# A change to a kernel

A Trainium2 kernel in raw Bass. Each change is traced through the code before it is run; then its result is given, and at the end why.

## The inputs

From the reference program:

~~~python
D_MODEL = 1024
BATCH = 1
SEQ = 1024
DEPTH = 1
CHUNK = 64
HEAD_DIM = 64
EPS = 1e-6
ROPE_THETA = 10000.0
A_HEADS = 4
A_LEFT_CHUNKS = 8
A_BAND = (A_LEFT_CHUNKS + 1) * CHUNK
REL_CLIP = 128
B_HEADS = 4
IDX_HEADS = 4
IDX_DIM = 64
TOPK_MAX = 256
Q_BLOCK = 128
C_WIDTH = 512
C_BLOCKS = 8
C_BLOCK_DIM = C_WIDTH // C_BLOCKS
C_CONV = 4
LRU_C = 8.0
N_BRANCH = 3
A_WIDTH = A_HEADS * HEAD_DIM
B_WIDTH = B_HEADS * HEAD_DIM
MIX_WIDTH = A_WIDTH + B_WIDTH + C_WIDTH
D_FF = -(-8 * D_MODEL // (3 * 256)) * 256
IN_SPLITS = (A_WIDTH, A_WIDTH, A_WIDTH,
             B_WIDTH, B_WIDTH, B_WIDTH,
             IDX_HEADS * IDX_DIM, IDX_DIM, IDX_HEADS,
             C_WIDTH, C_WIDTH,
             N_BRANCH * D_MODEL)
D_IN = sum(IN_SPLITS)
DEPTH_2 = 2
GRID_W = 64
CTX_LEN = 256
NEG = -1e30
ROPE_DIM = 64
A_HEADS_2 = 8
A_KV_HEADS = 2
A_HEAD_DIM = ROPE_DIM
A_WINDOW = 128
B_HEAD_DIM = ROPE_DIM
C_HEADS = 4
C_Q_RANK = 256
C_KV_RANK = 128
C_NOPE_DIM = 128
C_ROPE_DIM = ROPE_DIM
def setup_inputs(seed=0):
    out = dict(first_inputs(seed))
    for name, value in second_inputs(seed + 1).items():
        if name != "x":
            out[name + "_2"] = value
    return out
def setup_inputs(seed=0):
    import zlib
    import numpy as np
    out = dict(_drawn_inputs(seed))
    spreads = {}
    factors = {'g_mix': 4.74,
     'qk_gain_a': 8.0,
     'rel_bias': 8.0,
     'qk_gain_b': 8.0,
     'g_idx_k': 8.0,
     'conv_b': 2.806,
     'lru_ba': 8.0,
     'lru_bx': 8.0,
     'b_gate': 8.0,
     'g_ffn': 3.933,
     'ev_norm_g_2': 8.0,
     'ev_b_ada_2': 3.501,
     'ev_a_sink_2': 8.0,
     'ev_b_lambda_2': 8.0,
     'ev_b_subln_g_2': 8.0,
     'od_norm_g_2': 8.0,
     'od_b_ada_2': 5.267,
     'od_c_q_norm_g_2': 8.0,
     'od_c_kv_norm_g_2': 8.0,
     'od_d_rpb_2': 64.0,
     'final_norm_g_2': 9.018}
    for name, (base, spread) in spreads.items():
        noise = np.random.default_rng([zlib.crc32(name.encode()), seed]).standard_normal(out[name].shape)
        drawn = base * np.exp(spread * noise) if base else spread * noise
        out[name] = jnp.asarray(drawn.astype(out[name].dtype))
    for name, factor in factors.items():
        out[name] = (out[name] * factor).astype(out[name].dtype)
    return out
~~~

## The kernel

This version passes the check below. Parts that the changes do not touch are left out, as marked.

~~~python
import numpy as np
import concourse.bass as bass
from concourse import mybir
F = mybir.dt.float32
R = mybir.dt.float32r
ACT = mybir.ActivationFunctionType
ALU = mybir.AluOpType
AX = mybir.AxisListType
P = 128
T = 1024
TC = 1280
EPS = 1e-6
NEG = -1e30
OUT_OF_RANGE = -3.0e38
TAKEN = -3.3e38
FFN_GROUPS = [4, 4, 4, 4, 3, 3]
CH1 = [(0, 512), (512, 512)]
CH2 = [(0, 512), (512, 512), (1024, 256)]
def weight_tiles():
    tiles = [("iq0", 8, 128), ("iq1", 8, 128), ("ikw", 8, 68)]
    for j in range(4):
        tiles += [(f"cx{j}", 8, 128), (f"cy{j}", 8, 128)]
# ... lines 23 to 63 left out
def weight_offsets():
    at, out = 0, {}
    for name, kt, m in weight_tiles():
        out[name] = (at, kt, m)
        at += P * kt * m
    return out, at
VECS = [("g_mix", 8), ("aq_g", 1), ("ak_g", 1), ("bq_g", 1), ("bk_g", 1), ("ik_g", 1), ("conv_w", 16),
# ... lines 71 to 73 left out
CONSTS = [("ident", 128), ("o1024", 128), ("o64", 128), ("o256", 128), ("o128", 128), ("swap32", 128),
          ("swap16", 128), ("win", 384), ("col", 64)]
def offsets(table):
    at, out = 0, {}
    for name, n in table:
        out[name] = (at, n)
        at += n
    return out, at
class Tok:
    def __init__(self, sem, value=None):
        self.sem, self.value, self.wanted = sem, value, False
class Slot:
    def __init__(self, sem):
        self.sem, self.count = sem, 0
class Queue:
    def __init__(self, sem):
        self.sem, self.items, self.last = sem, [], None
    def wait(self, *toks):
        for t in toks:
            if isinstance(t, (list, tuple)):
                self.wait(*t)
            elif t is not None:
                t.wanted = True
                self.items.append((None, t))
    def op(self, fn, *waits):
        self.wait(*waits)
        t = Tok(self.sem)
        self.items.append((fn, t))
        self.last = t
        return t
    def dma(self, out, in_, slot, *waits):
        self.wait(*waits)
        slot.count += 16
        t = Tok(slot.sem, slot.count)
        self.items.append((lambda e: e.dma_start(out, in_), t))
        return t
    def number(self):
        n = 0
        for fn, t in self.items:
            if fn is not None and t.sem is self.sem and t.wanted:
                n += 1
                t.value = n
# ... lines 116 to 129 left out
    def __init__(self, nc):
        self.nc, self.at, self.n, self.marks = nc, (nc.sbuf_base + 63) // 64 * 64, 0, []
    def __call__(self, shape, dt=F):
        size = 4
        for s in shape[1:]:
            size *= s
        t = self.nc.alloc_sbuf_tensor_at(f"m{self.n}", list(shape), dt, offset=self.at)
        self.n += 1
        self.at += (size + 63) // 64 * 64
        assert self.at <= self.nc.sbuf_usable_end, (self.at, self.nc.sbuf_usable_end)
        return t
    def __enter__(self):
        self.marks.append(self.at)
        return self
    def __exit__(self, *a):
        self.at = self.marks.pop()
    def over(self, at):
        self.marks.append(self.at)
        self.at = at
        return _Over(self)
class _Over:
    def __init__(self, mem):
        self.mem = mem
    def __enter__(self):
        return self.mem
    def __exit__(self, *a):
        self.mem.at = self.mem.marks.pop()
def build(nc, w, vec_d, cst_d, tab_d, xT, ctxT, biasA, biasD, lruw, out):
    W_AT, _ = weight_offsets()
    V_AT, NVEC = offsets(VECS)
    C_AT, NCST = offsets(CONSTS)
    sems = {}
    def sem(name):
        sems[name] = nc.alloc_semaphore(name)
        return sems[name]
    PE, A, V, G, SP = (Queue(sem(f"s_{n}")) for n in ("pe", "act", "dve", "pool", "sp"))
# ... lines 166 to 169 left out
    PS = nc.alloc_psum_tensor("PS", [P, 4096], F)
    x1_d = nc.dram_tensor("x1_scratch", [8, P, T], F, kind="Internal").ap()
    y_d = nc.dram_tensor("y_scratch", [8, P, TC], F, kind="Internal").ap()
    g_d = nc.dram_tensor("g_scratch", [24, P, T], F, kind="Internal").ap()
    def move(out_ap, in_ap, *waits, q=None):
        q = q or G
        pool = free_slots if q is G else hw_slots
        s = pool[0]
        pool.append(pool.pop(0))
        if s.count:
            q.wait(Tok(s.sem, s.count))
        t = q.dma(out_ap, in_ap, s, *waits)
        pending.append(t)
        return t
    def barrier():
        lasts = [q.last for q in (PE, A, V, G) if q.last is not None]
        for q in (PE, A, V, G):
            q.wait(*[t for t in lasts if t is not q.last], *pending)
        pending.clear()
    bank_free = [[] for _ in range(8)]
    turn, fill_turn = [0], [0]
    def bank(b):
        return PS[:, 512 * b:512 * b + 512]
    def take(first=0, n=6):
        b = first + turn[0] % n
        turn[0] += 1
        PE.wait(*bank_free[b])
        return b
    def fill_bank(banks):
        if not banks:
            return take()
        b = banks[fill_turn[0] % len(banks)]
        fill_turn[0] += 1
        PE.wait(*bank_free[b])
        return b
    h_at = mem.at
    Hh = mem([P, 8, TC], R)
    Hl = mem([P, 8, TC], R)
    NRAW, NSPL = 2, 2
# ... lines 209 to 214 left out
    tabs = mem([P, 2, T])
# ... lines 216 to 219 left out
    nsink = mem([P, 8])
    def vc(name, i=0, n=1):
        a = V_AT[name][0] + i
        return vec[:, a:a + n]
    def cc(name, r=P, n=None):
        a, m = C_AT[name]
        return cst[0:r, a:a + (n or m)]
# ... lines 227 to 233 left out
    def w_load(upto):
        while st["load"] < min(upto, len(order)):
            i = st["load"]
            name, kt, m = order[i]
            s = i % NRAW
            at = W_AT[name][0]
            loaded[i] = SP.dma(raw[s][:, 0:kt * m],
                               w[at:at + P * kt * m].rearrange("(p c) -> p c", p=P), raw_slot[s], *raw_free[s])
            st["load"] += 1
# ... lines 243 to 260 left out
        _, kt, m = order[i]
# ... lines 262 to 266 left out
            def release(tok):
                raw_free[r] = [tok]
            return (lambda k: raw[r][:, k * m:(k + 1) * m]), kt, release
        s, toks = parts[i]
        PE.wait(*toks)
        def release(tok):
            spl_free[s] = [tok]
        return (lambda k: (whi[s][:, k * m:(k + 1) * m], wlo[s][:, k * m:(k + 1) * m])), kt, release
    def mm3(o, L, Rr, start, stop):
        PE.op(lambda e: e.matmul(o, L[0], Rr[0], start=start, stop=False))
        PE.op(lambda e: e.matmul(o, L[0], Rr[1], start=False, stop=False))
        return PE.op(lambda e: e.matmul(o, L[1], Rr[0], start=False, stop=stop))
    def mm(o, L, Rr, start=True, stop=True):
        return PE.op(lambda e: e.matmul(o, L, Rr, start=start, stop=stop))
    def linear_steps(name, rhs, chunks, evac, rows=P, banks=None):
        get, kt, release = w_get(name)
        for n, (t0, tn) in enumerate(chunks):
            b = fill_bank(banks)
            o = bank(b)[0:rows, 0:tn]
            for k in range(kt):
                tok = mm3(o, get(k), rhs(k, t0, tn), k == 0, k == kt - 1)
                if k == kt - 1:
                    bank_free[b] = evac(o, t0, tn, tok)
                    if n == len(chunks) - 1:
                        release(tok)
                yield
    def linear(*args, **kw):
        for _ in linear_steps(*args, **kw):
            pass
    class Fill:
        def __init__(self, jobs, steps):
            self.jobs, self.left, self.done = jobs, steps, 0
        def pull(self, n):
            for _ in range(n):
                if next(self.jobs, self) is self:
                    self.left = 0
                    return
                self.left, self.done = max(0, self.left - 1), self.done + 1
        def drain(self):
            for _ in self.jobs:
                pass
            self.left = 0
    h_ready = {}
    def h_rhs(k, t0, tn):
        PE.wait(*h_ready.get((k, t0), []))
        return Hh[:, k, t0:t0 + tn], Hl[:, k, t0:t0 + tn]
    def act(out_, in_, f, *waits, **kw):
        return A.op(lambda e: e.activation(out_, in_, f, **kw), *waits)
    def split(hi, lo, src, *waits):
        t1 = A.op(lambda e: e.copy(hi, src), *waits)
        t2 = V.op(lambda e: e.tensor_tensor(lo, src, hi.bitcast(F), ALU.subtract), *waits, t1)
        return [t1, t2]
    def tt(out_, a, b, op, *waits, q=None):
        return (q or V).op(lambda e: e.tensor_tensor(out_, a, b, op), *waits)
    def ts(out_, a, s1, s2, o0, o1, *waits):
        if s2 is None:
            return V.op(lambda e: e.tensor_scalar(out_, a, s1, None, o0), *waits)
        return V.op(lambda e: e.tensor_scalar(out_, a, s1, s2, o0, o1), *waits)
    def stt(out_, a, s, b, o0, o1, *waits, q=None):
        return (q or V).op(lambda e: e.scalar_tensor_tensor(out=out_, in0=a, scalar=s, in1=b, op0=o0, op1=o1), *waits)
    def root(rs, ps, tok):
        n = rs.shape[0]
        t = act(rs, ps, ACT.Sqrt, tok, bias=epst[0:n, 0:1])
        return V.op(lambda e: e.reciprocal(rs, rs), t), t
    class Squares:
        def __init__(self, rs, sq):
            self.rs, self.sq = rs, sq
            self.free, self.n, self.t = [[] for _ in sq], 0, {}
        def add(self, c, x, tn, *waits):
            r = self.rs[c][:, 0:tn]
            if c not in self.t:
                self.t[c] = act(r, x, ACT.Square, *waits)
                return
            i = self.n % len(self.sq)
            self.n += 1
            q = self.sq[i][:, 0:tn]
            t = act(q, x, ACT.Square, *waits, self.free[i])
            self.t[c] = tt(r, r, q, ALU.add, self.t[c], t)
            self.free[i] = [self.t[c]]
    def norm_bufs(ns, nr, nt, pieces=None):
        pieces = pieces or [mem([P, 512]) for _ in range(ns + nr + nt)]
        return pieces[0:ns], pieces[ns:ns + nr], pieces[ns + nr:ns + nr + nt]
    def norm_split(src, kt, ones, chunks, g, shift, ready, hi, lo, bufs, sums=None):
        sq, rs, tmp = bufs
        if sums is None:
# ... lines 352 to 356 left out
        for c, (t0, tn) in enumerate(chunks):
# ... lines 358 to 362 left out
        for c, (t0, tn) in enumerate(chunks):
# ... lines 364 to 368 left out
        for c, (t0, tn) in enumerate(chunks):
# ... lines 370 to 392 left out
    with mem:
        mem([P, 7872])
        low_end = mem.at
        X = mem([P, 8, T])
        bufs = [norm_bufs(2, 1, 3) for _ in CH1]
# ... lines 398 to 404 left out
    for q in (PE, A, V, G):
        q.wait(*t_c, t_e)
    def copy_to(dst, scale=1.0):
        toks = []
        def evac(o, t0, tn, tok):
            d = dst(t0, tn)
            if scale == 1.0:
                t = A.op(lambda e: e.copy(d, o), tok)
            else:
                t = A.op(lambda e: e.mul(d, o, scale), tok)
            toks.append(t)
            return [t]
        evac.toks = toks
        return evac
    def post(items, bufs, between=None, after=()):
        work = [(it, t0, tn) for it in items for t0, tn in it[2]]
        out_t, old = [], list(after)
        deep = len(bufs) // 2
        for w0 in range(0, len(work), deep):
# ... lines 424 to 429 left out
            normed = [c for c in batch if c["gain"] is not None]
            for c in normed:
                t = act(c["x"], c["z"], ACT.Square, *c["t"], *old)
                PE.wait(t)
                c["b"] = take()
                c["o"] = bank(c["b"])[0:c["rows"], 0:c["tn"]]
                c["m"] = mm(c["o"], cc("o64", c["rows"], c["rows"]), c["x"])
            if normed and between:
                between()
            for c in normed:
                t, ta = root(c["x"], c["o"], c["m"])
                bank_free[c["b"]] = [ta]
                c["t"] = [stt(c["z"], c["z"], c["gain"][0:c["rows"], :], c["x"], ALU.mult, ALU.mult, t, *c["t"])]
            for c in batch:
                if c["swap"]:
                    PE.wait(*c["t"])
                    b = take()
                    o = bank(b)[0:c["rows"], 0:c["tn"]]
                    m = mm(o, cc(c["swap"], c["rows"], c["rows"]), c["z"])
                    cos, sin = (tabs[0:c["rows"], i, c["t0"]:c["t0"] + c["tn"]] for i in range(2))
                    tg = tt(c["x"], c["z"], cos, ALU.mult, *c["t"], *old, q=G)
                    tv = tt(c["y"], o, sin, ALU.mult, m, *old)
                    bank_free[b] = [tv]
                    c["t"] = [tg, tv, m]
            if between:
                between()
            last = []
            for c in batch:
                if c["swap"]:
                    c["t"] = [tt(c["z"], c["x"], c["y"], ALU.add, *c["t"])]
                last += split(c["hi"], c["lo"], c["z"], *c["t"])
            old = last
            out_t += last
        return out_t
    def to_token_major(z, tiles, parts_, z_toks):
        out_t = []
        for _ in token_major_steps(z, tiles, parts_, z_toks, None, out_t):
            pass
        return out_t
    def token_major_steps(z, tiles, parts_, z_toks, banks, out_t):
        PE.wait(*z_toks)
        for k0 in range(0, tiles, 4):
            n = min(4, tiles - k0)
            b = fill_bank(banks)
            for i in range(n):
                o = PS[:, 512 * b + 128 * i:512 * b + 128 * i + 128]
                src = z[:, (k0 + i) * 128:(k0 + i) * 128 + 128]
                m = PE.op(lambda e, o=o, src=src: e.transpose(o, src, ident))
            o = PS[:, 512 * b:512 * b + 128 * n].rearrange("p (a c) -> p a c", c=128)
            t_h = [act(vh[:, k0:k0 + n, c0:c0 + fn], o[:, :, f0:f0 + fn], ACT.Copy, m)
                   for vh, _, c0, f0, fn in parts_]
            bank_free[b] = [tt(vl[:, k0:k0 + n, c0:c0 + fn], o[:, :, f0:f0 + fn],
                               vh[:, k0:k0 + n, c0:c0 + fn].bitcast(F), ALU.subtract, *t_h)
                            for vh, vl, c0, f0, fn in parts_]
            out_t += bank_free[b]
            yield
    def post_steps(items, bufs, banks, done):
        n, free = 0, [[] for _ in bufs]
        for z, chunks, gain, swap, toks in items:
            for t0, tn in chunks:
                i = n % len(bufs)
                n += 1
                zc, x, t = z[:, t0:t0 + tn], bufs[i][:, 0:tn], list(toks)
                if gain is not None:
                    t1 = act(x, zc, ACT.Square, *t, free[i])
                    yield
                    PE.wait(t1)
                    b = fill_bank(banks)
                    o = bank(b)[:, 0:tn]
                    m = mm(o, cc("o64"), x)
                    t1, ta = root(x, o, m)
                    bank_free[b] = [ta]
                    t = free[i] = [stt(zc, zc, gain, x, ALU.mult, ALU.mult, t1, *t)]
                    yield
                if swap and t0 < T:
                    PE.wait(*t)
                    b = fill_bank(banks)
                    o = bank(b)[:, 0:tn]
                    m = mm(o, cc(swap), zc)
                    cos, sin = (tabs[:, a, t0:t0 + tn] for a in range(2))
                    tg = tt(zc, zc, cos, ALU.mult, m, *t, q=G)
                    tv = tt(x, o, sin, ALU.mult, m, free[i])
                    bank_free[b] = [tv]
                    t = free[i] = [tt(zc, zc, x, ALU.add, tg, tv)]
                    yield
                done += t
    class Attention:
        def __init__(self, s_banks, pt_banks, o_banks, fill_banks, width, npt=2, second=0):
            self.s_at = [512 * b[0] for b in s_banks]
            self.s_banks, self.pt_banks, self.o_banks, self.fill_banks = s_banks, pt_banks, o_banks, fill_banks
            self.E = [mem([P, width]) for _ in range(4 + second)]
            self.second = second
            self.S = [mem([P, 8]) for _ in range(4 + second)]
            self.pth = [mem([P, 512], R) for _ in range(npt)]
            self.ptl = [mem([P, 512], R) for _ in range(npt)]
            self.npt = npt
            ne = len(self.E)
            self.e_free = [[] for _ in range(ne)]
            self.e_unread = [False] * ne
            self.pt_free = [[] for _ in range(self.npt)]
            self.ns = self.nb = self.nr = self.np = 0
            self.n_e = [0, 0]
        def start(self):
            self.s_free = [[t for b in banks for t in bank_free[b]] for banks in self.s_banks]
            self.todo, self.behind = [], None
        def qk(self, f):
            s = f["s"] = self.ns % len(self.s_at)
            self.ns += 1
            out_ = []
            for c0, cn, terms in f["chunks"]:
                at = self.s_at[s] + c0
                while cn:
                    m = min(cn, 512 - at % 512)
# ... lines 543 to 547 left out
        def soft1(self, f):
# ... lines 549 to 551 left out
            while self.e_unread[e]:
                self.step()
            f["e"], free = e, self.e_free[e]
            E, S = self.E[e], self.S[e]
            f["E"], f["S"] = E, S
            f["pad_t"] = []
            for c in f.get("pads", ()):
                pad = E[:, c:c + 128]
                f["pad_t"].append(G.op(lambda e_: e_.memset(pad, 0.0), *free))
            V.wait(f["tok"], free)
            scale, pieces = f.get("scale", 1.0), f["pieces"]
            base = self.s_at[f["s"]]
            mt, f["exp"] = [], []
            for a, (c0, n, e0, bias) in enumerate(pieces):
                src, d = PS[:, base + c0:base + c0 + n], E[:, e0:e0 + n]
                if bias is None:
                    neg = len(pieces) == 1 and scale == 1.0
                    o = S[:, 0:1] if neg else S[:, 1 + a:2 + a]
                    mt.append(self.reduce(o, src, neg))
# ... lines 571 to 582 left out
        def reduce(self, o, src, neg):
            return V.op(lambda e: e.tensor_reduce(o, src, AX.X, ALU.max, negate=neg))
        def biased(self, d, src, bias, o):
            return V.op(lambda e: e.tensor_tensor_reduce(d, src, bias, 1.0, OUT_OF_RANGE, ALU.add, ALU.max, o))
        def soft2(self, f):
            S, scale = f["S"], f.get("scale", 1.0)
            A.wait(f["nm_t"], self.e_free[f["e"]])
            et = []
            for d, src, a in f["exp"]:
                et.append(act(d, src, ACT.Exp, bias=S[:, 0:1], scale=scale, accum_out=S[:, 3 + a:4 + a]))
            self.s_free[f["s"]] = [f["mt"][-1], et[-1]]
            if "sink" in f:
                et.append(act(S[:, 5:6], vc("sink", f["sink"]), ACT.Exp, bias=S[:, 0:1]))
            f["et"] = et
        def soft3(self, f):
            S, E = f["S"], f["E"]
# ... lines 599 to 628 left out
        def queue(self, u):
# ... lines 630 to 636 left out
            O = PS[:, 512 * ob:512 * ob + 256]
            st_ = {}
            def turn_over(g):
# ... lines 640 to 642 left out
                self.nb += 1
                PE.wait(*bank_free[b])
                i = 0
                for e0, _, _ in groups[g]:
# ... lines 647 to 659 left out
            def multiply(g):
                r, (hi_t, lo_t) = st_[g]
                PE.wait(hi_t)
                if g == 0:
                    PE.wait(*bank_free[ob])
                last = g == len(groups) - 1
                for i, (_, vh, vl) in enumerate(groups[g]):
# ... lines 667 to 676 left out
            def step_of(g):
                def fn():
                    turn_over(g)
                    if self.behind:
                        self.behind()
                    self.behind = lambda: multiply(g)
                return fn
            self.todo += [step_of(g) for g in range(len(groups))]
        def turn(self, o, s):
            return PE.op(lambda e: e.transpose(o, s, ident))
        def step(self):
            self.todo.pop(0)()
# ... lines 689 to 752 left out
        def finish(self, late):
            u, f = late
            self.soft3(f)
            if f is u["fronts"][-1]:
                while self.todo:
                    self.step()
                self.queue(u)
    class Keys:
        def __init__(self, hi, lo, p0, p1, a):
            self.hi, self.lo, self.p0, self.p1, self.a = hi, lo, p0, p1, a
        def __call__(self, n):
            return self.hi[self.p0:self.p1, self.a:self.a + n], self.lo[self.p0:self.p1, self.a:self.a + n]
        def after(self, n):
            return Keys(self.hi, self.lo, self.p0, self.p1, self.a + n)
    def pair(hi, lo, p0, p1, a, n):
        return hi[p0:p1, a:a + n], lo[p0:p1, a:a + n]
    def s_start(n):
        return 128 if n % 512 == 128 and n > 512 else 0
    def y_store(j, yt, n, *waits):
        return move(y_d[j][:, 0:n], yt[:, 0:n], *waits)
    for c, (t0, tn) in enumerate(CH1):
# ... lines 774 to 788 left out
    with mem:
        score = [mem([P, 128 * (b + 1)]) for b in range(8)]
        with mem:
# ... lines 792 to 824 left out
            for b in range(2, 8):
                n = 128 * (b + 1)
                sc = score[b]
                for h in range(4):
# ... lines 829 to 831 left out
                    for x_ in banks:
                        PE.wait(*bank_free[x_])
                    for c0 in range(0, n, 512):
                        cn = min(512, n - c0)
# ... lines 836 to 850 left out
        with mem:
# ... lines 852 to 890 left out
            for b in (6, 7):
                PE.wait(*bank_free[b])
            m_order = [(kind, m_) for kind in ("od",) for m_ in range(24)]
            def modulate(n):
                for kind, m_ in m_order[:n]:
                    get, kt, release = w_get(f"{kind[0]}a{m_}")
                    for k in range(8):
                        m = mm(PS[:, 512 * m_bank[kind] + 2 * m_:512 * m_bank[kind] + 2 * m_ + 2], get(k),
                               csil[:, 2 * k:2 * k + 2], k == 0, k == 7)
                    release(m)
                del m_order[:n]
                return m
            e_slot, e_load, e_done = [Slot(sem(f"s_e{i}")) for i in range(6)], [], []
            def e_fetch(upto):
                while len(e_load) < min(upto, 24):
                    n = len(e_load)
                    at_ = W_AT[f"ea{n}"][0]
                    e_load.append(SP.dma(ring[n % 6][:, :], w[at_:at_ + P * 1024].rearrange("(p c) -> p c", p=P),
                                         e_slot[n % 6], *e_done[n - 6:n - 5] if n >= 6 else []))
            def modulate_first(n):
                PE.wait(e_load[n])
                for k in range(8):
                    m = mm(PS[:, 512 * m_bank["ev"] + 2 * n:512 * m_bank["ev"] + 2 * n + 2],
                           ring[n % 6][:, 128 * k:128 * k + 128], csil[:, 2 * k:2 * k + 2], k == 0, k == 7)
                e_done.append(m)
                e_fetch(n + 6)
# ... lines 917 to 922 left out
                    def ev_s(o, t0, tn, tok):
                        g_t.append(act(gd[:, t0:t0 + tn], o, ACT.Sigmoid, tok, gf, bias=vc("b_gate", 8 * i + d)))
                        return [g_t[-1]]
# ... lines 926 to 941 left out
            t = ts(sa[:, :], sa[:, :], 0.0, None, ALU.max, None, t)
            t = stt(sd_[:, :], sd_[:, :], 2.0, sa[:, :], ALU.mult, ALU.add, t)
            t = ts(c8[:, :], sd_[:, :], -8.0, None, ALU.mult, None, t)
            t_s = [ts(nc8[:, :], sd_[:, :], 8.0, None, ALU.mult, None, t), t]
# ... lines 946 to 950 left out
            for c in range(4):
                s = c
                tg = act(gl[c][:, :], gl[c][:, :], ACT.Gelu_apprx_tanh, gl_t[c])
                A.wait(prev_scan)
                t = ts(u[:, :], xc[s][:, 0:T], vc("conv_w", c), vc("conv_b", c), ALU.mult, ALU.add, *xc_t[c], prev_scan)
                for j in range(1, 4):
                    t = stt(u[:, :], xc[s][:, j:j + T], vc("conv_w", 4 * j + c), u[:, :], ALU.mult, ALU.add, t)
                m_t = modulate(6)
                PE.wait(t, t_l)
                for w_i, (dst, bn) in enumerate(((r, "lru_ba"), (i_, "lru_bx"))):
                    for t0, tn in CH1:
                        b = take()
                        m = mm(bank(b), lw[:, c, w_i, :], u[:, t0:t0 + tn])
                        ts_ = act(dst[:, t0:t0 + tn], bank(b), ACT.Sigmoid, m, bias=vc(bn, c))
                        bank_free[b] = [ts_]
                ta = act(a_[:, :], r[:, :], ACT.Exp, ts_, scale=c8[:, c:c + 1])
                tth = act(th[:, :], r[:, :], ACT.Tanh, scale=nc8[:, c:c + 1])
                t = tt(i_[:, :], i_[:, :], u[:, :], ALU.mult, ts_)
                t1 = tt(r[:, :], a_[:, :], a_[:, :], ALU.mult, ta, tth)
                t1 = stt(r[:, :], r[:, :], 1.0, th[:, :], ALU.add, ALU.mult, t1, tth)
                t2 = act(r[:, :], r[:, :], ACT.Sqrt, t1)
                t = tt(i_[:, :], i_[:, :], r[:, :], ALU.mult, t, t2)
                t = V.op(lambda e: e.tensor_tensor_scan(th[:, :], a_[:, :], i_[:, :], 0.0, ALU.mult, ALU.add), t, ta)
                t = tt(yc[:, :], th[:, :], gl[s][:, :], ALU.mult, t, tg, t_y)
                prev_scan = t
                t_y = y_store(4 + c, yc, T, t)
            st["lo"] = V
            for kind in ("ev", "od"):
                b, (mod, gs) = m_bank[kind], mods[kind]
                o = PS[:, 512 * b:512 * b + 48].rearrange("p (a c) -> p a c", c=2)
                bb = vc(f"{kind}_b", 0, 24).rearrange("p (a c) -> p a c", c=1).to_broadcast([P, 24, 2])
                t = tt(mod[:, :, :], o, bb, ALU.add, m_t)
                bank_free[b] = [t]
                for s in range(2):
                    stt(gs[:, :, s], mod[:, 8:16, s], 1.0, vc(f"{kind}_g", 0, 8), ALU.add, ALU.mult, t)
            barrier()
        with mem:
            zq, zk, zv = (mem([P, T]) for _ in range(3))
            yt = zv
            qh, ql, kh, kl = (mem([P, T], R) for _ in range(4))
            vh, vl = mem([P, 8, 128], R), mem([P, 8, 128], R)
            g2 = {kind: mem([P, 1]) for kind in "ab"}
            bias = mem([P, 2, 640])
            at = Attention([[0, 1], [2, 3]], [4, 5], [6], [7], T)
            bufs = [x[:, a:a + 512] for x in at.E for a in (0, 512)]
            pieces = [mem([P, 512]) for _ in range(2)]
            t_g = {kind: ts(g2[kind][:, :], vc(f"{kind}q_g"), 0.125, None, ALU.mult, None) for kind in "ab"}
            ev = {}
            def qk_jobs(kind, j, banks):
                for s, z in (("q", zq), ("k", zk)):
                    e_ = copy_to(lambda t0, tn: z[:, t0:t0 + tn])
                    yield from linear_steps(f"{kind}{s}{j}", h_rhs, CH1, e_, banks=banks)
                    ev[s] = e_.toks
            order_ab = [("a", 0), ("a", 1), ("b", 0), ("b", 1)]
            for _ in qk_jobs("a", 0, None):
                pass
            t_y = None
            bias_t = [move(bias[:, :, :], biasA[:, 0:2, :])]
            ready = []
            for n_ab, (kind, j) in enumerate(order_ab):
                if kind == "a":
                    V.wait(*bias_t)
                    for i in range(2):
                        for d in (bias[0:64, i, 576:640], bias[64:128, i, 0:64]):
                            t = V.op(lambda e, d=d: e.memset(d, NEG))
                    V.wait(t)
                nxt = order_ab[n_ab + 1:n_ab + 2]
                done = []
                def value_steps(banks):
                    A.wait(t_y)
                    e_ = copy_to(lambda t0, tn: zv[:, t0:t0 + tn])
                    yield from linear_steps(f"{kind}v{j}", h_rhs, CH1, e_, banks=banks)
                    ev["v"] = e_.toks
                def steps():
                    if n_ab:
                        yield from value_steps(at.fill_banks)
                        yield from token_major_steps(zv, 8, [(vh, vl, 0, 0, 128)], ev["v"], at.fill_banks, [])
                    for k_, j_ in nxt:
                        yield from qk_jobs(k_, j_, at.fill_banks)
                        sw = "swap32" if k_ == "b" else None
                        yield from post_steps([(zk, CH1, vc(f"{k_}k_g"), sw, ev["k"]),
                                               (zq, CH1, g2[k_][:, :], sw, ev["q"] + [t_g[k_]])],
                                              pieces, at.fill_banks, done)
                def tail(tok):
                    if nxt == [("a", 1)]:
                        bias_t[:] = [move(bias[:, :, :], biasA[:, 2:4, :], V.last)]
                    if nxt:
                        ready[:] = split(kh[:, :], kl[:, :], zk[:, :], *done, tok)
                        ready.extend(split(qh[:, :], ql[:, :], zq[:, :], *done, tok))
                if n_ab == 0:
                    v_fill = Fill(value_steps(None), 16)
                    ready += post([(zq, P, CH1, g2[kind], None, qh, ql, ev["q"] + [t_g[kind]]),
                                   (zk, P, CH1, vc(f"{kind}k_g"), None, kh, kl, ev["k"])], bufs,
                                  lambda: v_fill.pull(8))
                    v_fill.drain()
                    ready += to_token_major(zv, 8, [(vh, vl, 0, 0, 128)], ev["v"])
                    barrier()
                units = []
                for b0 in range(0, 8, 2):
                    lo = max(0, b0 - 4) if kind == "a" else 0
                    tiles = range(lo, b0 + 2)
                    for i in range(2):
                        rows = slice(64 * i, 64 * i + 64)
                        fronts = []
                        for b in (b0, b0 + 1):
                            first = max(0, b - 4) if kind == "a" else 0
                            n = 128 * (b + 1 - first)
                            bi = bias[:, i, 640 - n:640] if kind == "a" else score[b][:, :]
                            q = pair(qh, ql, 64 * i, 64 * i + 64, 128 * b, 128)
                            s0 = s_start(n)
                            fronts.append({
                                "pieces": [(s0, n, 128 * (first - lo), bi)],
                                "chunks": [(s0, n, [(q, Keys(kh, kl, 64 * i, 64 * i + 64, 128 * first))])],
                                "pads": [128 * (y - lo) for y in tiles if not first <= y <= b]})
                        yd = yt[rows, 128 * b0:128 * b0 + 256]
                        units.append({"fronts": fronts,
                                      "keys": [(128 * (y - lo), vh[:, y, :], vl[:, y, :]) for y in tiles],
                                      "evac": lambda o, m, yd=yd, rows=rows: [act(yd, o[rows, :], ACT.Copy, m)]})
                more = (12 if nxt and nxt[0][0] == "b" else 8) + 32 if nxt else 0
                at.run(units, ready, Fill(steps(), more + (18 if n_ab else 0)), 18 if n_ab else 0, tail)
                t_y = y_store((0 if kind == "a" else 2) + j, yt, T, A.last)
            barrier()
    with mem:
        Yh, Yl = mem([P, 8, T], R), mem([P, 8, T], R)
        t_tab = move(tabs[:, :, :], tab_d[1].rearrange("a p t -> p a t"))
        gate = [mem([P, T]) for _ in range(5)]
        mg = mem([P, 512])
        t1b = mem([P, 512])
        g_free = [[] for _ in range(5)]
        y_ready = []
        for k in range(8):
            t_d = move(gate[k % 5][:, :], y_d[k][:, 0:T], *g_free[k % 5])
            g_free[k % 5] = split(Yh[:, k, :], Yl[:, k, :], gate[k % 5][:, :], t_d)
            y_ready += g_free[k % 5]
        PE.wait(*y_ready)
        sig, t_m = [], []
        for d in range(8):
            get, kt, release = w_get(f"wb{d}")
            for c, (t0, tn) in enumerate(CH1):
                last = None
                for i, (k0, k1) in enumerate(((0, 2), (2, 4), (4, 8))):
                    b = take()
                    for k in range(k0, k1):
                        m = mm3(bank(b), get(k), (Yh[:, k, t0:t0 + tn], Yl[:, k, t0:t0 + tn]), k == k0, k == k1 - 1)
                    n = 3 * d + i
                    while len(sig) < min(n + 3, 24):
                        x = len(sig)
                        sig.append(move(gate[(x + 3) % 5][:, :], g_d[8 * (x % 3) + x // 3], *g_free[(x + 3) % 5]))
                    if i == 0:
                        last = tt(mg[:, :], bank(b), gate[(n + 3) % 5][:, t0:t0 + tn], ALU.mult, m, sig[n], *t_m)
                        bank_free[b] = [last]
                    else:
                        t = tt(t1b[:, :], bank(b), gate[(n + 3) % 5][:, t0:t0 + tn], ALU.mult, m, sig[n], last)
                        bank_free[b] = [t]
                        last = tt(mg[:, :], mg[:, :], t1b[:, :], ALU.add, t, last)
                    g_free[(n + 3) % 5] = [last]
# ... lines 1107 to 1109 left out
    def load_split(src_d, n):
        with mem:
            s = [mem([P, TC]) for _ in range(3)]
            fr = [[], [], []]
            for k in range(8):
                t_d = move(s[k % 3][:, 0:n], src_d[k][:, 0:n], *fr[k % 3])
                fr[k % 3] = split(Hh[:, k, 0:n], Hl[:, k, 0:n], s[k % 3][:, 0:n], t_d)
        return [t for f in fr for t in f]
    with mem:
        X = mem([P, 8, TC])
        GM = max(FFN_GROUPS)
        uh, ul = mem([P, GM, T], R), mem([P, GM, T], R)
        sg = [mem([P, 512]) for _ in range(2)]
        bufs = norm_bufs(1, 3, 2)
        t_x = [move(X[:, :, 0:T], xT.rearrange("k p t -> p k t")),
               move(X[:, :, T:TC], ctxT.rearrange("k p t -> p k t"))]
        V.wait(*t_x)
        def add_to(d, sums=None):
            def evac(o, t0, tn, tok):
                x = X[:, d, t0:t0 + tn]
                t = tt(x, x, o, ALU.add, tok)
                if sums:
                    sums.add(t0 // 512, x, tn, t)
                return [t]
            return evac
        def x_at(k, t0, tn):
            return X[:, k, t0:t0 + tn]
        def hh_at(k, t0, tn):
            return Hh[:, k, t0:t0 + tn]
        def hl_at(k, t0, tn):
            return Hl[:, k, t0:t0 + tn]
# ... lines 1141 to 1153 left out
                def ev_g(o, t0, tn, tok):
                    c = t0 // 512
                    sil[c] = act(sg[c][:, :], o, ACT.Silu, tok, sg_free[c])
                    return [sil[c]]
                def ev_u(o, t0, tn, tok):
                    c = t0 // 512
                    t = tt(sg[c][:, :], sg[c][:, :], o, ALU.mult, tok, sil[c])
                    sg_free[c] = split(uh[:, f, t0:t0 + tn], ul[:, f, t0:t0 + tn], sg[c][:, :], t)
                    return [t]
# ... lines 1163 to 1174 left out
        def cond_of(c):
            return 1 if c == 2 else 0
        def modulated(kind, bufs, sums):
            m_, g_ = mods[kind]
            return norm_split(x_at, 8, cc("o1024"), CH2, lambda k, c: g_[:, k, cond_of(c):cond_of(c) + 1],
                              lambda k, c: m_[:, k, cond_of(c):cond_of(c) + 1], [], hh_at, hl_at, bufs, sums)
# ... lines 1181 to 1183 left out
    def gate_evac(gt, n=TC):
        toks = []
        def evac(o, t0, tn, tok):
            toks.append(act(gt[:, t0:t0 + tn], o, ACT.Silu, tok))
            return [toks[-1]]
        evac.toks = toks
        return evac
    def plain(yt, rows, b0, free):
        yd = yt[rows, 128 * b0:128 * b0 + 256]
        return lambda o, m: [act(yd, o[rows, :], ACT.Copy, m, *free)]
    def gated(yt, gt, rows, b0):
        yd, gd = yt[rows, 128 * b0:128 * b0 + 256], gt[rows, 128 * b0:128 * b0 + 256]
        return lambda o, m: [tt(yd, o[rows, :], gd, ALU.mult, m)]
    with mem:
# ... lines 1198 to 1200 left out
        zq, zk, zv, zg, yt = (mem([P, TC]) for _ in range(5))
        qh, ql, kh, kl = (mem([P, TC], R) for _ in range(4))
        pieces = [zg[:, 0:512], zg[:, 512:1024]]
        ev = {}
        def next_steps(chunks, nxt, banks):
            for s, z, scale in (("q", zq, 0.125), ("k", zk, 1.0), ("v", zv, 1.0)):
                if s in nxt:
                    e_ = copy_to(lambda t0, tn: z[:, t0:t0 + tn], scale)
                    yield from linear_steps(nxt[s], h_rhs, chunks[s], e_, banks=banks)
                    ev[s] = e_.toks
        def rotate_steps(nxt, banks, done):
            yield from post_steps([(z, CH2, None, "swap16", ev[s]) for s, z in (("k", zk), ("q", zq)) if s in nxt],
                                  pieces, banks, done)
        def gate_steps(name, chunks, free, banks):
            A.wait(*free)
            e_ = copy_to(lambda t0, tn: zg[:, t0:t0 + tn])
            yield from linear_steps(name, h_rhs, chunks, e_, banks=banks)
        def parts_of(nxt, *waits):
            toks = split(kh[:, :], kl[:, :], zk[:, :], *waits) if "k" in nxt else []
            return toks + split(qh[:, :], ql[:, :], zq[:, :], *waits)
        CHE = {s: CH2 for s in "qkv"}
        for _ in next_steps(CHE, {"q": "eq0", "k": "ek0", "v": "ev"}, None):
# ... lines 1223 to 1225 left out
        done = []
        for _ in rotate_steps("qk", None, done):
# ... lines 1228 to 1240 left out
                def steps():
                    if j == 0:
                        yield from token_major_steps(zv, 10, [(vh[i], vl[i], c, 64 * i, 64) for i in range(2)
                                                              for c in (0, 64)], ev["v"], at.fill_banks, [])
                    yield from next_steps(CHE, nxt, at.fill_banks)
                    yield from rotate_steps(nxt, at.fill_banks, done)
                def tail(tok):
                    ready[:] = parts_of(nxt, *done, tok)
# ... lines 1249 to 1275 left out
        with mem.over(inner_at):
# ... lines 1277 to 1280 left out
            t_g8 = ts(g8[:, :], vc("subln"), 1.0 - (0.8 - 0.6), None, ALU.mult, None)
            def finish_steps(h, free, banks):
                t_s = act(zg[:, :], zg[:, :], ACT.Silu, A.last)
                for t0, tn in CH2:
# ... lines 1285 to 1300 left out
                def steps():
                    if h:
                        yield from finish_steps(h - 1, ready, at.fill_banks)
                    yield from token_major_steps(zv, 10, [(vh, vl, 0, 0, 128)], ev["v"], at.fill_banks, [])
                    yield from next_steps(CHE, nxt, at.fill_banks)
                    yield from rotate_steps(nxt, at.fill_banks, done)
                def tail(tok):
                    if h < 3:
                        ready[:] = parts_of("qk", *done, tok)
# ... lines 1310 to 1331 left out
    with mem:
        X = mem([P, 8, TC])
        PE.wait(*load_split(y_d, TC))
        mem([P, 9216])
        bufs = norm_bufs(1, 3, 2)
# ... lines 1337 to 1339 left out
        def add_gated(d, sums=None):
            def evac(o, t0, tn, tok):
                s, x = 1 if t0 >= T else 0, X[:, d, t0:t0 + tn]
                t = stt(x, o, mod[:, 16 + d, s:s + 1], x, ALU.mult, ALU.add, tok)
                if sums:
                    sums.add(t0 // 512, x, tn, t)
                return [t]
            return evac
# ... lines 1348 to 1355 left out
    with mem:
# ... lines 1357 to 1359 left out
        at = Attention([[0, 1], [2, 3]], [4, 5], [6], [7], T)
        zq, zk, zv, zg, yt = mem([P, T]), mem([P, TC]), mem([P, TC]), mem([P, T]), mem([P, T])
        qh, ql = mem([P, T], R), mem([P, T], R)
        kh, kl = mem([P, TC], R), mem([P, TC], R)
        CHO = {"q": CH1, "k": CH2, "v": CH2}
        for _ in next_steps(CHO, {s: f"d{s}0" for s in "qkv"}, None):
# ... lines 1366 to 1368 left out
        START = {0: (0, 7), 1: (0, 5), 6: (8, 3), 7: (8, 1)}
        def bias_load(j, *free):
            toks = []
            for i in range(2):
                t = move(bt[i][:, :, :], biasD[2 * j + i], *free)
                cm = cc("col").rearrange("p (a c) -> p a c", a=1).to_broadcast([P, 14, 64])
                toks.append(tt(bt[i][:, :, :], bt[i][:, :, :], cm, ALU.add, t, q=G))
            return toks
        def bias_inner(toks):
            V.wait(*toks)
            for i in range(2):
                t = V.op(lambda e, i=i: e.tensor_copy(bi[i][:, :], bt[i][:, 2:12, :].rearrange("p a c -> p (a c)")))
                for rows, c0, c1 in (((0, 64), 512, 640), ((64, 128), 0, 64), ((64, 128), 576, 640)):
                    t = V.op(lambda e, i=i, rows=rows, c0=c0, c1=c1: e.memset(bi[i][rows[0]:rows[1], c0:c1], NEG), t)
# ... lines 1383 to 1388 left out
            def steps():
                yield from token_major_steps(zv, 10, [(vh, vl, 0, 0, 128)], ev["v"], at.fill_banks, [])
                yield from next_steps(CHO, nxt, at.fill_banks)
            def hook():
                if j < 3:
                    bias_t[:] = bias_load(j + 1, V.last)
            def tail(tok):
                if j < 3:
                    ready[:] = parts_of("qk", *ev["q"], *ev["k"], tok)
                    bias_inner(bias_t)
# ... lines 1399 to 1415 left out
                            "pieces": [(s0, n, 128 * (first - tiles[0]), bias), (s0 + n, 256, 768, None)],
# ... lines 1417 to 1428 left out
    SC = 192.0 ** -0.5
# ... lines 1430 to 1471 left out
            def q_rhs(k, t0, tn):
                return cqh[:, k, t0:t0 + tn], cql[:, k, t0:t0 + tn]
            def kv_rhs(k, t0, tn):
                return ckh[:, t0:t0 + tn], ckl[:, t0:t0 + tn]
            def ev_split(hi, lo):
                toks = []
                def evac(o, t0, tn, tok):
                    t = split(hi[:, t0:t0 + tn], lo[:, t0:t0 + tn], o, tok)
                    toks.extend(t)
                    return t
                evac.toks = toks
                return evac
# ... lines 1484 to 1511 left out
    with mem:
        X = mem([P, 8, T])
# ... lines 1514 to 1520 left out
        sq = [mem([P, 512]) for _ in range(2)]
        rs = [mem([P, 512]) for _ in range(2)]
        n, sq_free, sums = 0, [[], []], []
        for c, (t0, tn) in enumerate(CH1):
# ... lines 1525 to 1554 left out
        def _(e):
            PE.emit(e)
        @block.scalar
        def _(e):
            A.emit(e)
        @block.vector
        def _(e):
            V.emit(e)
        @block.gpsimd
        def _(e):
            G.emit(e)
        @block.sync
        def _(e):
            SP.emit(e)
def columns(v):
    return np.ascontiguousarray(np.asarray(v).reshape(-1, P).T)
def constants():
# ... lines 1572 to 1595 left out
    tabs = []
    for a, sign in ((ang1, np.where(d % 64 < 32, -1.0, 1.0)), (ang2, np.where(d % 32 < 16, -1.0, 1.0))):
        a = a.astype(np.float64)
        tabs.append([np.tile(np.cos(a).T, (2, 1)), np.tile((np.sin(a) * sign[None, :]).T, (2, 1))])
    return cst, np.array(tabs).astype(f)
def layout(inp):
# ... lines 1602 to 1605 left out
    ev = np.split(i["ev_w_in_2"][0], np.cumsum([512, 128, 128, 512, 512, 512]), axis=1)
# ... lines 1607 to 1610 left out
    DFF = fo.shape[0]
    parts = {}
    def cols(a, j):
        return a[:, 128 * j:128 * j + 128]
# ... lines 1615 to 1617 left out
        k_ = ev[1][:, 64 * j:64 * j + 64]
# ... lines 1619 to 1648 left out
    at, total = weight_offsets()
# ... lines 1650 to 1652 left out
    def two(v):
        return np.concatenate([v, v])[:, None]
# ... lines 1655 to 1669 left out
    cst, tabs = constants()
# ... lines 1671 to 1684 left out
def kernel(**inputs):
# ... lines 1686 to 1690 left out
    for name, a in arrays.items():
        feed[f"in_{name}"] = np.ascontiguousarray(a)
        args.append(nc.dram_tensor(f"in_{name}", a.shape, F, kind="ExternalInput").ap())
    out = nc.dram_tensor("out_0", (8, P, T), F, kind="ExternalOutput").ap()
# ... lines 1695 to 1699 left out
~~~

## The check

Each version is built for the chip and then run in the instruction-level simulator with its race detector on. The run must end, and the outputs must be finite and agree with the reference within bounds. A version can fail by a data race, a semaphore race, a deadlock, NaN or inf, wrong values, a read of memory that it has not written, or a refusal by the build. The simulator fills memory that was never written with NaN and refuses most reads of bytes that still belong to an earlier tile.

## Change 1, to the kernel above

~~~diff
--- before.py
+++ after.py
@@ -484,35 +484,46 @@
             out_t += bank_free[b]
             yield
     def post_steps(items, bufs, banks, done):
-        n, free = 0, [[] for _ in bufs]
-        for z, chunks, gain, swap, toks in items:
-            for t0, tn in chunks:
-                i = n % len(bufs)
-                n += 1
-                zc, x, t = z[:, t0:t0 + tn], bufs[i][:, 0:tn], list(toks)
-                if gain is not None:
-                    t1 = act(x, zc, ACT.Square, *t, free[i])
+        free = [[] for _ in bufs]
+        work = [(it, t0, tn) for it in items for t0, tn in it[1]]
+        for w0 in range(0, len(work), len(bufs)):
+            batch = []
+            for i, ((z, _, gain, swap, toks), t0, tn) in enumerate(work[w0:w0 + len(bufs)]):
+                batch.append({"i": i, "z": z[:, t0:t0 + tn], "x": bufs[i][:, 0:tn], "t": list(toks), "t0": t0,
+                              "tn": tn, "gain": gain, "swap": swap if t0 < T else None})
+            normed = [c for c in batch if c["gain"] is not None]
+            for c in normed:
+                c["sq"] = act(c["x"], c["z"], ACT.Square, *c["t"], free[c["i"]])
+                yield
+            for c in normed:
+                PE.wait(c["sq"])
+                b = fill_bank(banks)
+                o = bank(b)[:, 0:c["tn"]]
+                m = mm(o, cc("o64"), c["x"])
+                t, ta = root(c["x"], o, m)
+                bank_free[b] = [ta]
+                c["t"] = free[c["i"]] = [stt(c["z"], c["z"], c["gain"], c["x"], ALU.mult, ALU.mult, t, *c["t"])]
+                yield
+                yield
+            for c in batch:
+                if c["swap"]:
+                    PE.wait(*c["t"])
+                    b = fill_bank(banks)
+                    o = bank(b)[:, 0:c["tn"]]
+                    m = mm(o, cc(c["swap"]), c["z"])
+                    cos, sin = (tabs[:, a, c["t0"]:c["t0"] + c["tn"]] for a in range(2))
+                    tg = tt(c["z"], c["z"], cos, ALU.mult, m, *c["t"], q=G)
+                    tv = tt(c["x"], o, sin, ALU.mult, m, free[c["i"]])
+                    bank_free[b] = [tv]
+                    c["t"] = free[c["i"]] = [tt(c["z"], c["z"], c["x"], ALU.add, tg, tv)]
                     yield
-                    PE.wait(t1)
-                    b = fill_bank(banks)
-                    o = bank(b)[:, 0:tn]
-                    m = mm(o, cc("o64"), x)
-                    t1, ta = root(x, o, m)
-                    bank_free[b] = [ta]
-                    t = free[i] = [stt(zc, zc, gain, x, ALU.mult, ALU.mult, t1, *t)]
-                    yield
-                if swap and t0 < T:
-                    PE.wait(*t)
-                    b = fill_bank(banks)
-                    o = bank(b)[:, 0:tn]
-                    m = mm(o, cc(swap), zc)
-                    cos, sin = (tabs[:, a, t0:t0 + tn] for a in range(2))
-                    tg = tt(zc, zc, cos, ALU.mult, m, *t, q=G)
-                    tv = tt(x, o, sin, ALU.mult, m, free[i])
-                    bank_free[b] = [tv]
-                    t = free[i] = [tt(zc, zc, x, ALU.add, tg, tv)]
-                    yield
-                done += t
+                done += c["t"]
+    def weave(main, side, every):
+        for n, _ in enumerate(main):
+            yield
+            if n % every == every - 1:
+                next(side, None)
+        yield from side
     class Attention:
         def __init__(self, s_banks, pt_banks, o_banks, fill_banks, width, npt=2, second=0):
             self.s_at = [512 * b[0] for b in s_banks]
@@ -996,14 +1007,14 @@
             pieces = [mem([P, 512]) for _ in range(2)]
             t_g = {kind: ts(g2[kind][:, :], vc(f"{kind}q_g"), 0.125, None, ALU.mult, None) for kind in "ab"}
             ev = {}
-            def qk_jobs(kind, j, banks):
-                for s, z in (("q", zq), ("k", zk)):
-                    e_ = copy_to(lambda t0, tn: z[:, t0:t0 + tn])
-                    yield from linear_steps(f"{kind}{s}{j}", h_rhs, CH1, e_, banks=banks)
-                    ev[s] = e_.toks
+            def qk_job(s, z, kind, j, banks):
+                e_ = copy_to(lambda t0, tn: z[:, t0:t0 + tn])
+                yield from linear_steps(f"{kind}{s}{j}", h_rhs, CH1, e_, banks=banks)
+                ev[s] = e_.toks
             order_ab = [("a", 0), ("a", 1), ("b", 0), ("b", 1)]
-            for _ in qk_jobs("a", 0, None):
-                pass
+            for s, z in (("q", zq), ("k", zk)):
+                for _ in qk_job(s, z, "a", 0, None):
+                    pass
             t_y = None
             bias_t = [move(bias[:, :, :], biasA[:, 0:2, :])]
             ready = []
@@ -1026,11 +1037,12 @@
                         yield from value_steps(at.fill_banks)
                         yield from token_major_steps(zv, 8, [(vh, vl, 0, 0, 128)], ev["v"], at.fill_banks, [])
                     for k_, j_ in nxt:
-                        yield from qk_jobs(k_, j_, at.fill_banks)
                         sw = "swap32" if k_ == "b" else None
-                        yield from post_steps([(zk, CH1, vc(f"{k_}k_g"), sw, ev["k"]),
-                                               (zq, CH1, g2[k_][:, :], sw, ev["q"] + [t_g[k_]])],
-                                              pieces, at.fill_banks, done)
+                        yield from qk_job("q", zq, k_, j_, at.fill_banks)
+                        yield from weave(qk_job("k", zk, k_, j_, at.fill_banks),
+                                         post_steps([(zq, CH1, g2[k_][:, :], sw, ev["q"] + [t_g[k_]])],
+                                                    pieces, at.pt_banks, done), 2)
+                        yield from post_steps([(zk, CH1, vc(f"{k_}k_g"), sw, ev["k"])], pieces, at.pt_banks, done)
                 def tail(tok):
                     if nxt == [("a", 1)]:
                         bias_t[:] = [move(bias[:, :, :], biasA[:, 2:4, :], V.last)]
@@ -1066,7 +1078,7 @@
                         units.append({"fronts": fronts,
                                       "keys": [(128 * (y - lo), vh[:, y, :], vl[:, y, :]) for y in tiles],
                                       "evac": lambda o, m, yd=yd, rows=rows: [act(yd, o[rows, :], ACT.Copy, m)]})
-                more = (12 if nxt and nxt[0][0] == "b" else 8) + 32 if nxt else 0
+                more = (8 if nxt and nxt[0][0] == "b" else 6) + 32 if nxt else 0
                 at.run(units, ready, Fill(steps(), more + (18 if n_ab else 0)), 18 if n_ab else 0, tail)
                 t_y = y_store((0 if kind == "a" else 2) + j, yt, T, A.last)
             barrier()
~~~

### Trace

1. Hunks in order.
 - `post_steps`: per-chunk loop becomes batches of `len(bufs)`. Touches `bufs`, the local `free`, `bank_free`, A/V/G/PE tokens and `done`. A normed chunk now has three yields, plus one with swap.
 - `weave`: new. Advances a side generator once per `every` main steps.
 - `qk_jobs` becomes `qk_job(s, z, ...)`. Touches `zq`, `zk`, `ev`.
 - `steps()` of the ab section: q projection, then k projection woven with q's post, then k's post in a second `post_steps` call. Post banks change from `at.fill_banks` [7] to `at.pt_banks` [4, 5].
 - `more`: 12 and 8 become 8 and 6.

2. Names and operands. `z` in `qk_job` is a parameter, so the `copy_to` lambda keeps its tile. `ev["q"]` is read when the argument list of `weave` is built, after `yield from qk_job("q", ...)` has set it. `ev["k"]` is read after `weave` ends, once its main generator is exhausted. The matmuls, activations and G's `tensor_tensor` keep their memories: G touches only `c["z"]` and `cos`, both SBUF, so the Trainium skill's ban on GpSimd in PSUM is kept.

3. Step counts. For b: q job 2 chunks x 8 = 16. `weave` consumes the 16 k steps, with 8 side calls covering q's 2 squares + 4 norm yields + 2 swaps. Then k post has 8. Total 40 = 8 + 32. For a: 16 + 16 + 6 = 38 = 6 + 32. The constants agree with the generators.

4. Shared banks 4 and 5. Could a post matmul overwrite transposes still being read? `fill_bank` does `PE.wait(*bank_free[b])`, and `turn_over` prints the same wait after `self.nb += 1`. In `post_steps` no yield stands between `b = fill_bank(banks)` and `bank_free[b] = [ta]` or `[tv]`, and those tokens are the last readers: Sqrt on A, and the sine product on V. `fill_turn` also advances for bank 7, which merely changes which of 4 or 5 is picked. The assignment ending `turn_over`'s use is left out. The printed side closes.

5. One normed chunk inside a call. Square (A) writes x; `mm` waits `c["sq"]`; Sqrt waits m; reciprocal waits Sqrt; stt waits the reciprocal. With swap, PE waits stt, `tg` and `tv` wait m, and the add waits both. `tv` overwrites x after stt, whose token is in `free[c["i"]]`. Ordered.

6. The other caller, `rotate_steps`: with both k and q in `nxt`, six chunks, two buffers, batches (k0, k512), (k1024, q0), (q512, q1024). `free` lives across batches of one call. Chunk 1024 has swap None and adds its incoming tokens to `done`. In batch 2, q0 uses buffer 1, whose free token is k512's add. It closes.

7. `zq` processed while k is projected: the k job reads Hh, Hl and weights and writes `zk`, not `zq`. `tail` splits `zq` after `*done`, to which both calls append. The tile z is ordered.

8. The `pieces` buffers across the two calls. Formerly one call held both items, and the second item's Square waited `free[i]`. Now each call runs `free = [[] for _ in bufs]`. Which wait orders the k call's Square after the q call's last reader of the same buffer? Only `c["t"] = list(toks)` with toks = `ev["k"]`, since `free[c["i"]]` is empty. Those tokens are A's own copies of `zk`, each waiting on the last matmul of its own chunk of the k projection.

9. By hand for nxt = ("b", j), counting pulls from the start of `weave`, which yields before its side call.
 - Pull 2: q Square 0. Pull 4: q Square 1.
 - Pulls 6 and 10: norm 0 and norm 1; pulls 8 and 12 are the bare yields.
 - Pull 14: swap 0, ending in V add 0, which reads `pieces[0]`.
 - Pull 15: main step 15, the chunk 1 evac copy of `zk`.
 - Pull 16: swap 1: PE matmul, G cosine product, V sine product writing `pieces[1]`, V add 1 reading it after tg. Main ends, the side ends, the k call starts, and A gets Square 0 into `pieces[0]`.
 - Pull 17: A gets Square 1 into `pieces[1]`.

10. Does `ev["k"]` order them indirectly? The chunk 1 copy enters A in pull 15, before swap 1 exists, so it cannot carry tv or add 1. For `pieces[0]`, the copy waits for PE. PE waited for stt 0 in pull 14 before swap 0's matmul, but add 0 comes later, and pull 15's matmuls wait for neither tg nor add 0. Square 0 and Square 1 thus carry no token of the V adds. The engines have separate instruction streams and synchronise only by semaphores, as the Trainium skill's big picture page states, so A's queue order gives nothing against V.

11. Could attention work between pulls supply the order? An Exp waiting on `nm_t`, a V operation, covers an add only if that V operation was queued after the add and the Exp stands before the Square on A. `run` is left out, so the placement of pulls is not visible. The counts give 40 pulls, 58 with values, over 16 fronts, more than two per front. Several pulls therefore share one front, and pulls 16 and 17 are adjacent. Covering is needed in both runs whose nxt is b, for both buffers. `fill.drain`, where used, puts nothing between them. Such cover would be accidental.

12. Is the overlap wide? Add 1 must await matmul, G product and V product; Square 1 awaits only copies already near completion. A could write squares into `pieces[1]` even before tv writes sines there. The k mean square and q's rotated values could then both be wrong.

13. The same question for nxt = ("a", 1): no swap. Stt 0 and stt 1, the last readers, are queued in pulls 6 and 10, and Squares at 16 and 17. Six or more pulls span attention fronts with Exps waiting on V, so cover is likely there. Between heads, `tail`'s A copies wait on `*done`, which holds V's last tokens, so fresh `free` lists are harmless there.

14. Deadlock: each new wait names a token already queued earlier in build order, so no cycle arises. Space is unchanged.

15. Weighing. Banks, tile z, step counts and names hold. The lost `free` list between the q and k calls leaves A's Square writes to `pieces` unordered against V's sine write and final add in the two b runs. Only unseen interleaving could hide it. The forecast is a data race in SBUF on `pieces`, with wrong values as its later consequence.

Verdict before the run: it fails with a data race (chance of passing: 24 in 100).

### Result

The version failed with a data race.

~~~text
RaceCondition: Single-core race (core 0)
WRITE(m108_157) without proper synchronization with prior op READ(m108_157) which is DVE instruction #777, but this WRITE is only synchronized with DVE instructions through #775.
Prior Instruction I-27277 : DVE TensorTensor wait:S[s_dve]>=724 out=[dt.float32@m84_133_set:[[1024, 128], [1, 512]]] in=[dt.float32@m84_133_set:[[1024, 128], [1, 512]], dt.float32@m108_157_set:[[512, 128], [1, 512]]] op=AluOpType.add  update:S[s_dve]++1
Current Instruction I-21838 : ACT Activation wait:S[s_act]>=330 out=[dt.float32@m108_157_set:[[512, 128], [1, 512]]] in=[dt.float32@m85_134_set:[[1024, 128], [1, 512]], 0, 1, 0] func=ActivationFunctionType.Square  update:S[s_act]++1
~~~

## Trying a fix

Steps 8 and 9 found it. Allocation order from zq = m84 and zk = m85 makes m108 `pieces[0]`. DVE #777 is q's add 0; ACT I-21838 is k's Square 0, waiting only on s_act and covered through DVE #775. It needs q's `done` tokens.

~~~diff
--- before.py
+++ after.py
@@ -1043,5 +1043,5 @@
                                          post_steps([(zq, CH1, g2[k_][:, :], sw, ev["q"] + [t_g[k_]])],
                                                     pieces, at.pt_banks, done), 2)
-                        yield from post_steps([(zk, CH1, vc(f"{k_}k_g"), sw, ev["k"])], pieces, at.pt_banks, done)
+                        yield from post_steps([(zk, CH1, vc(f"{k_}k_g"), sw, ev["k"] + done)], pieces, at.pt_banks, done)
                 def tail(tok):
                     if nxt == [("a", 1)]:
~~~

`weave` exhausts its side before the k call is built, so `done` then holds both final V tokens of q, and the new list is a snapshot. Both k Squares wait on them; each add already waits on its sine product. The a run gets its stt tokens likewise. Yields, space and banks stay the same, and the waits name work already queued. The remaining risk is a hidden fault in the sharing of banks 4 and 5 inside left-out lines. Chance of passing: 86 in 100.

The patched version passed the check.

The pass confirms that q's tokens in `done` were the missing order; the patched version was not run on a chip. The patch cures the fault. It orders slightly more than the buffers need, since k's Square 0 now also waits for add 1, which reads the other buffer. The batches, `weave` and the shared banks 4 and 5 stay. The one edit was tested alone, and the printed code shows no second place to mend.

## Why change 1 failed

A scratch buffer may be written again only after its last reader, and across engines only waited tokens, directly or through a chain of waits, give that order. The rule comes from the code's tokens and the message; the Trainium skill's architecture page says engines run in parallel and synchronise only through semaphores. Before the change, one call's `free[i]` carried the `zk` item's last reader of each buffer to the `zq` item's Square.

On a chip. The Square could overwrite the sine product before the add reads it and corrupt q (not run).

The trace in hindsight. Steps 8 to 10 decided it and hold: the fresh `free` list, then the absence of any indirect order through `ev["k"]`. Recounted: 8 + 32 and 6 + 32 pulls agree with the yields, and with pulls numbered from 0 swap 0 falls in pull 14, the last copy in 15, swap 1 and Square 0 in 16.

The result settles step 11's doubt for `pieces[0]`: the waits that reached the Square stop short of the add. Step 11 rested on the left-out `run`. Step 13's "cover is likely there" was a guess; the message does not speak of that run. Step 12's wrong values were not run. The patched version orders both buffers explicitly, in the a run too, and no second fault was named.

To carry over. When one generator call is split into two that share scratch buffers, check whether its per-buffer free tokens are local; the second call's first write to each buffer must still come after the first call's last reader of it. Pass those tokens in, unless other waits already carry that order.
